# Filler matmuls on the tensor engine around the layer norms, activation transposes and output projection

A Trainium2 kernel in raw Bass, reviewed for correctness before it was run.

## The reference

~~~python
import math
import jax, jax.numpy as jnp
from jax import lax
import numpy as np
D_MODEL = 1024
BATCH = 1
SEQ = 256
DEPTH = 2
D_MIX = D_MODEL
HG_HEADS = 4
HG_WIDTH = D_MIX // 4
HG_HEAD_DIM = HG_WIDTH // HG_HEADS
HG_KEY_DIM = 64
HG_CHUNK = 16
LRU_WIDTH = D_MIX // 4
LRU_BLOCKS = 4
LRU_BLOCK_DIM = LRU_WIDTH // LRU_BLOCKS
CONV_WIDTH = 4
LRU_C = 8.0
DA_WIDTH = D_MIX - HG_WIDTH - LRU_WIDTH
DA_HEADS = 4
DA_HEAD_DIM = DA_WIDTH // (2 * DA_HEADS)
Q_BLOCK = 128
D_FF = 3584
N_EXPERTS = 8
TOP_K = 2
N_DENSE = (DEPTH + 1) // 2
N_MOE = DEPTH // 2
DN_ALPHA = (2.0 * DEPTH) ** 0.25
DN_BETA = (8.0 * DEPTH) ** -0.25
EPS = 1e-5
PROJ_SIZES = (HG_HEADS * HG_KEY_DIM, HG_HEADS * HG_KEY_DIM, HG_WIDTH, HG_WIDTH,
              LRU_WIDTH, LRU_WIDTH, DA_WIDTH, DA_WIDTH, DA_WIDTH)
PROJ_SPLITS = tuple(sum(PROJ_SIZES[:i + 1]) for i in range(len(PROJ_SIZES) - 1))
D_PROJ = sum(PROJ_SIZES)
kernel_name = 'hybrid_hgrn2_rglru_diffattn_moe_deepnorm'
def _layer_norm(x, g, b):
    xf = x.astype(jnp.float32)
    mu = jnp.mean(xf, axis=-1, keepdims=True)
    var = jnp.mean(jnp.square(xf - mu), axis=-1, keepdims=True)
    y = (xf - mu) * lax.rsqrt(var + EPS) * g.astype(jnp.float32) + b.astype(jnp.float32)
    return y.astype(x.dtype)
def _rms_heads(x, g, n_heads):
    B, S, W = x.shape
    xf = x.astype(jnp.float32).reshape(B, S, n_heads, W // n_heads)
    xf = xf * lax.rsqrt(jnp.mean(jnp.square(xf), axis=-1, keepdims=True) + EPS)
    return xf.reshape(B, S, W) * g.astype(jnp.float32)
def _hgrn2(q_raw, f_raw, i_raw, g_raw, lb, norm_g):
    B, S, _ = q_raw.shape
    H, DK, DV, C = HG_HEADS, HG_KEY_DIM, HG_HEAD_DIM, HG_CHUNK
    N = S // C
    z = f_raw.astype(jnp.float32)
    lbv = lb.astype(jnp.float32)
    logf = jnp.log(lbv + (1.0 - lbv) * jax.nn.sigmoid(z))
    k = (1.0 - lbv) * jax.nn.sigmoid(-z)
    q = jax.nn.silu(q_raw.astype(jnp.float32))
    v = i_raw.astype(jnp.float32)
    def to_chunks(t, d):
        return t.reshape(B, N, C, H, d).transpose(0, 3, 1, 2, 4)
    q, logf, k, v = to_chunks(q, DK), to_chunks(logf, DK), to_chunks(k, DK), to_chunks(v, DV)
    b = jnp.cumsum(logf, axis=3)
    causal = jnp.tril(jnp.ones((C, C), dtype=bool))[:, :, None]
    rel = b[:, :, :, :, None, :] - b[:, :, :, None, :, :]
    decay = jnp.exp(jnp.where(causal, rel, -jnp.inf))
    scores = jnp.einsum('bhntk,bhnsk,bhntsk->bhnts', q, k, decay)
    o_intra = jnp.einsum('bhnts,bhnsv->bhntv', scores, v)
    b_last = b[:, :, :, -1:, :]
    u = jnp.einsum('bhnsk,bhnsv->bhnkv', k * jnp.exp(b_last - b), v)
    chunk_decay = jnp.exp(b_last[:, :, :, 0, :])
    def step(state, inp):
        d_n, u_n = inp
        return d_n[..., None] * state + u_n, state
    _, s_in = lax.scan(step, jnp.zeros((B, H, DK, DV), jnp.float32),
                       (jnp.moveaxis(chunk_decay, 2, 0), jnp.moveaxis(u, 2, 0)))
    s_in = jnp.moveaxis(s_in, 0, 2)
    o_inter = jnp.einsum('bhntk,bhnkv->bhntv', q * jnp.exp(b), s_in)
    o = (o_intra + o_inter).transpose(0, 2, 3, 1, 4).reshape(B, S, H * DV)
    return _rms_heads(o, norm_g, H) * jax.nn.silu(g_raw.astype(jnp.float32))
def _linear_combine(c1, c2):
    a1, b1 = c1
    a2, b2 = c2
    return a1 * a2, a2 * b1 + b2
def _rglru_block(x_raw, gate_raw, conv_w, conv_b, wa, ba, wx, bx, lam):
    B, S, W = x_raw.shape
    xc = lax.conv_general_dilated(x_raw, conv_w[:, None, :], window_strides=(1,),
                                  padding=[(CONV_WIDTH - 1, 0)],
                                  dimension_numbers=('NWC', 'WIO', 'NWC'),
                                  feature_group_count=W) + conv_b
    xb = xc.reshape(B, S, LRU_BLOCKS, LRU_BLOCK_DIM)
    r = jax.nn.sigmoid((jnp.einsum('bsgi,gij->bsgj', xb, wa).reshape(B, S, W) + ba).astype(jnp.float32))
    i = jax.nn.sigmoid((jnp.einsum('bsgi,gij->bsgj', xb, wx).reshape(B, S, W) + bx).astype(jnp.float32))
    log_a = LRU_C * r * jax.nn.log_sigmoid(lam.astype(jnp.float32))
    a = jnp.exp(log_a)
    u = jnp.sqrt(-jnp.expm1(2.0 * log_a)) * i * xc.astype(jnp.float32)
    _, h = lax.associative_scan(_linear_combine, (a, u), axis=1)
    return h * jax.nn.gelu(gate_raw.astype(jnp.float32))
def _diff_attention(q_raw, k_raw, v_raw, lq1, lk1, lq2, lk2, norm_g, layer):
    B, S, _ = q_raw.shape
    H, d = DA_HEADS, DA_HEAD_DIM
    lam_init = 0.8 - 0.6 * math.exp(-0.3 * layer)
    lam = (jnp.exp(jnp.sum(lq1.astype(jnp.float32) * lk1.astype(jnp.float32)))
           - jnp.exp(jnp.sum(lq2.astype(jnp.float32) * lk2.astype(jnp.float32))) + lam_init)
    q = q_raw.reshape(B, S, H, 2, d).transpose(0, 2, 3, 1, 4)
    k = k_raw.reshape(B, S, H, 2, d).transpose(0, 2, 3, 1, 4)
    v = v_raw.reshape(B, S, H, 2 * d).transpose(0, 2, 1, 3)
    scale = d ** -0.5
    outs = []
    for blk in range(S // Q_BLOCK):
        s0 = blk * Q_BLOCK
        s1 = s0 + Q_BLOCK
        sc = jnp.einsum('bhcqd,bhckd->bhcqk', q[:, :, :, s0:s1], k[:, :, :, :s1]).astype(jnp.float32) * scale
        mask = jnp.arange(s1)[None, :] <= (s0 + jnp.arange(Q_BLOCK))[:, None]
        p = jax.nn.softmax(jnp.where(mask, sc, -jnp.inf), axis=-1)
        w = p[:, :, 0] - lam * p[:, :, 1]
        outs.append(jnp.einsum('bhqk,bhkv->bhqv', w.astype(v.dtype), v[:, :, :s1]))
    o = jnp.concatenate(outs, axis=2).transpose(0, 2, 1, 3).reshape(B, S, H * 2 * d)
    return _rms_heads(o, norm_g, H) * (1.0 - lam_init)
def _mixer(x, w_in, w_out, lb, hg_norm_g, conv_w, conv_b, wa, ba, wx, bx, lru_lambda,
           lq1, lk1, lq2, lk2, da_norm_g, layer):
    proj = x @ w_in
    hq, hf, hi, hg, lx, lg, dq, dk, dv = jnp.split(proj, PROJ_SPLITS, axis=-1)
    o_hg = _hgrn2(hq, hf, hi, hg, lb, hg_norm_g)
    o_lru = _rglru_block(lx, lg, conv_w, conv_b, wa, ba, wx, bx, lru_lambda)
    o_da = _diff_attention(dq, dk, dv, lq1, lk1, lq2, lk2, da_norm_g, layer)
    o = jnp.concatenate([o_hg, o_lru, o_da], axis=-1).astype(x.dtype)
    return o @ w_out
def _swiglu(x, wg, wu, wd):
    return (jax.nn.silu(x @ wg) * (x @ wu)) @ wd
def _moe(x, router_w, wg, wu, wd):
    B, S, D = x.shape
    xf = x.reshape(B * S, D)
    logits = (xf @ router_w).astype(jnp.float32)
    top_v, top_i = lax.top_k(logits, TOP_K)
    gates = jax.nn.softmax(top_v, axis=-1)
    combine = jnp.sum(jax.nn.one_hot(top_i, N_EXPERTS, dtype=jnp.float32) * gates[..., None], axis=1)
    y = jnp.zeros_like(xf)
    for e in range(N_EXPERTS):
        y = y + combine[:, e:e + 1].astype(x.dtype) * _swiglu(xf, wg[e], wu[e], wd[e])
    return y.reshape(B, S, D)
def setup_inputs(seed: int = 0) -> dict:
    key = jax.random.key(seed)
    ks = jax.random.split(key, 28)
    def nrm(k, shape, scale):
        return jax.random.normal(k, shape, jnp.float32) * scale
    u = jax.random.uniform(ks[11], (DEPTH, LRU_WIDTH), jnp.float32, 0.9, 0.999)
    s = u ** (1.0 / LRU_C)
    return {
        'x': nrm(ks[0], (BATCH, SEQ, D_MODEL), 1.0),
        'w_in': nrm(ks[1], (DEPTH, D_MODEL, D_PROJ), D_MODEL ** -0.5),
        'w_out': nrm(ks[2], (DEPTH, D_MIX, D_MODEL), DN_BETA * D_MIX ** -0.5),
        'hg_lb_logits': nrm(ks[3], (DEPTH, HG_HEADS * HG_KEY_DIM), 0.5),
        'hg_norm_g': 1.0 + nrm(ks[4], (DEPTH, HG_WIDTH), 0.02),
        'lru_conv_w': nrm(ks[5], (DEPTH, CONV_WIDTH, LRU_WIDTH), CONV_WIDTH ** -0.5),
        'lru_conv_b': nrm(ks[6], (DEPTH, LRU_WIDTH), 0.01),
        'lru_wa': nrm(ks[7], (DEPTH, LRU_BLOCKS, LRU_BLOCK_DIM, LRU_BLOCK_DIM), LRU_BLOCK_DIM ** -0.5),
        'lru_ba': nrm(ks[8], (DEPTH, LRU_WIDTH), 0.01),
        'lru_wx': nrm(ks[9], (DEPTH, LRU_BLOCKS, LRU_BLOCK_DIM, LRU_BLOCK_DIM), LRU_BLOCK_DIM ** -0.5),
        'lru_bx': nrm(ks[10], (DEPTH, LRU_WIDTH), 0.01),
        'lru_lambda': jnp.log(s) - jnp.log1p(-s),
        'da_lq1': nrm(ks[12], (DEPTH, DA_HEAD_DIM), 0.1),
        'da_lk1': nrm(ks[13], (DEPTH, DA_HEAD_DIM), 0.1),
        'da_lq2': nrm(ks[14], (DEPTH, DA_HEAD_DIM), 0.1),
        'da_lk2': nrm(ks[15], (DEPTH, DA_HEAD_DIM), 0.1),
        'da_norm_g': 1.0 + nrm(ks[16], (DEPTH, DA_WIDTH), 0.02),
        'ln1_g': 1.0 + nrm(ks[17], (DEPTH, D_MODEL), 0.02),
        'ln1_b': nrm(ks[18], (DEPTH, D_MODEL), 0.02),
        'ln2_g': 1.0 + nrm(ks[19], (DEPTH, D_MODEL), 0.02),
        'ln2_b': nrm(ks[20], (DEPTH, D_MODEL), 0.02),
        'ffn_wg': nrm(ks[21], (N_DENSE, D_MODEL, D_FF), D_MODEL ** -0.5),
        'ffn_wu': nrm(ks[22], (N_DENSE, D_MODEL, D_FF), D_MODEL ** -0.5),
        'ffn_wd': nrm(ks[23], (N_DENSE, D_FF, D_MODEL), DN_BETA * D_FF ** -0.5),
        'router_w': nrm(ks[24], (N_MOE, D_MODEL, N_EXPERTS), D_MODEL ** -0.5),
        'moe_wg': nrm(ks[25], (N_MOE, N_EXPERTS, D_MODEL, D_FF), D_MODEL ** -0.5),
        'moe_wu': nrm(ks[26], (N_MOE, N_EXPERTS, D_MODEL, D_FF), D_MODEL ** -0.5),
        'moe_wd': nrm(ks[27], (N_MOE, N_EXPERTS, D_FF, D_MODEL), DN_BETA * D_FF ** -0.5),
    }
def reference(x, w_in, w_out, hg_lb_logits, hg_norm_g, lru_conv_w, lru_conv_b, lru_wa, lru_ba,
              lru_wx, lru_bx, lru_lambda, da_lq1, da_lk1, da_lq2, da_lk2, da_norm_g,
              ln1_g, ln1_b, ln2_g, ln2_b, ffn_wg, ffn_wu, ffn_wd, router_w, moe_wg, moe_wu, moe_wd):
    lb_p = jax.nn.softmax(hg_lb_logits.astype(jnp.float32), axis=0)
    lb_all = jnp.cumsum(lb_p, axis=0) - lb_p[0:1]
    for l in range(DEPTH):
        h = _mixer(x, w_in[l], w_out[l], lb_all[l], hg_norm_g[l], lru_conv_w[l], lru_conv_b[l],
                   lru_wa[l], lru_ba[l], lru_wx[l], lru_bx[l], lru_lambda[l],
                   da_lq1[l], da_lk1[l], da_lq2[l], da_lk2[l], da_norm_g[l], l)
        x = _layer_norm(DN_ALPHA * x + h, ln1_g[l], ln1_b[l])
        j = l // 2
        if l % 2 == 0:
            f = _swiglu(x, ffn_wg[j], ffn_wu[j], ffn_wd[j])
        else:
            f = _moe(x, router_w[j], moe_wg[j], moe_wu[j], moe_wd[j])
        x = _layer_norm(DN_ALPHA * x + f, ln2_g[l], ln2_b[l])
    return x
_drawn_inputs = setup_inputs
def setup_inputs(seed=0):
    import zlib
    import numpy as np
    out = dict(_drawn_inputs(seed))
    spreads = {}
    factors = {'hg_lb_logits': 3.98,
     'hg_norm_g': 22.731,
     'lru_conv_b': 6.298,
     'lru_ba': 200.0,
     'lru_bx': 176.546,
     'da_norm_g': 6.408}
    for name, (base, spread) in spreads.items():
        noise = np.random.default_rng([zlib.crc32(name.encode()), seed]).standard_normal(out[name].shape)
        drawn = base * np.exp(spread * noise) if base else spread * noise
        out[name] = __import__('jax').numpy.asarray(drawn.astype(out[name].dtype))
    for name, factor in factors.items():
        out[name] = (out[name] * factor).astype(out[name].dtype)
    return out
~~~

## The kernel before

This version passed the check below.

Parts that the change does not touch are left out, as marked.

~~~python
import math
from contextlib import ExitStack
import concourse.bass as bass
from concourse import mybir
P = 128
SLOT_RAW = 6
SLOT_SPLIT = 3
PIECE = 2048
FAR = -3.0e38
def decoder_trunk(nc, x, w_in, w_out, hg_lb_logits, hg_norm_g, lru_conv_w, lru_conv_b, lru_wa, lru_ba,
                  lru_wx, lru_bx, lru_lambda, da_lq1, da_lk1, da_lq2, da_lk2, da_norm_g,
                  ln1_g, ln1_b, ln2_g, ln2_b, ffn_wg, ffn_wu, ffn_wd, router_w, moe_wg, moe_wu, moe_wd, out):
    f32, f32r, bf16 = mybir.dt.float32, mybir.dt.float32r, mybir.dt.bfloat16
    i8, i32, u32 = mybir.dt.int8, mybir.dt.int32, mybir.dt.uint32
    ALU, ACT, AX = mybir.AluOpType, mybir.ActivationFunctionType, mybir.AxisListType.X
    _, SEQ, D = x.shape
    DEPTH = w_in.shape[0]
    TB = SEQ // P
    DC = D // P
    NCOL = w_in.shape[2] // 256
    F = ffn_wg.shape[2]
    FB = F // 512
    E = moe_wg.shape[1]
    TOP_K = 2
    HALF = P // 2
    HEAVY, OVER = 4, 4
    LIGHT = E - HEAVY
    FULL = HEAVY + OVER
    COLS = FULL + LIGHT
    ALPHA = (2.0 * DEPTH) ** 0.25
    EPS = 1e-5
    DA_HEADS, DA_DIM, HG_DIM = 4, 64, 64
    HG_LEVELS = 9
    assert (SEQ, D, DEPTH, NCOL, FB * 512, E) == (256, 1024, 2, 12, F, 8)
    HQ, HF, HI, HG, LX, LG, DQ, DK, DV = 0, 1, 2, 3, 4, 5, 6, 8, 10
    ORDER = [HQ, HF, LX, LG, HI, DQ, DQ + 1, DK, DK + 1, HG, DV, DV + 1]
    TOKEN_MAJOR = (HI, HG, DV, DV + 1)
    OUT_ORDER = [1, 0, 2, 3]
    N_MIX = NCOL + len(OUT_ORDER)
    N_FFN = 6 * FB
# ... lines 41 to 44 left out
    SEAM0 = ITEM0 + 4 + 6 * (FB - 2)
    assert N_FFN % SLOT_RAW == 0 and SLOT_RAW % SLOT_SPLIT == 0
    C_LB, C_HGN, C_CW, C_CB, C_BA, C_BX, C_LAM, C_DAN, N_VEC = 0, 4, 8, 24, 28, 32, 36, 40, 48
    ctx = ExitStack()
    with ctx:
        def sb(name, shape, dt=f32, where=ctx):
            return where.enter_context(nc.sbuf_tensor(name, shape, dt))
        def sem(name):
            return ctx.enter_context(nc.semaphore(name))
# ... lines 54 to 66 left out
        ones = sb("ones", [P, P])
        zeros = sb("zeros", [P, P], bf16)
        far_mask = sb("far_mask", [P, 2 * P])
        pair = sb("pair", [P, 7, P], i8)
        keep = [sb(f"keep{n}", [P, 2 * SEQ], bf16) for n in range(3)]
        eps = sb("eps", [P, 1])
        fold = sb("fold", [P, P])
# ... lines 74 to 172 left out
        bank = [ctx.enter_context(nc.psum_tensor(f"bank{k}", [P, 512], f32)) for k in range(8)]
# ... lines 174 to 219 left out
        def round_heads(r):
            return (1, (2 * r, 2 * r + 1)) if r < 2 else (0, tuple(range(DA_HEADS)))
        in_v = w_in.rearrange("l (c p) (b n) -> l b p c n", p=P, n=256)
        out_v = w_out.rearrange("l (q c p) n -> l q p c n", p=P, c=2)
# ... lines 224 to 229 left out
        def _(sp):
# ... lines 231 to 247 left out
            def load_mixer(l):
                for j in range(NCOL):
                    load(MIX0[l] + j, in_v[l, ORDER[j]], reuse=MIX0[l] + j >= SLOT_RAW)
                    if l == 0 and j == 0:
                        for t in range(TB):
                            sp.dma_start(xres[:, t, :], x[0, t * P:(t + 1) * P, :]).then_inc(x_in[t], 16)
                    if l == 0 and j == 2:
                        load_vectors()
                for j, q in enumerate(OUT_ORDER):
# ... lines 257 to 313 left out
        def _(pool):
# ... lines 315 to 319 left out
            def select(t, pattern, op, base, mult, fill=0.0):
                step(pool.affine_select(out=t, in_=t, pattern=pattern, compare_op=op, fill=fill,
                                        base=base, channel_multiplier=mult))
            step(pool.memset(zeros[:, :], 0.0))
            step(pool.memset(ident[:, :], 0.0))
            pool.affine_select(out=ident[:, :], in_=ident[:, :], pattern=[[-1, P]], compare_op=ALU.not_equal,
                               fill=1.0, base=0, channel_multiplier=1).then_inc(consts, 1)
            for g, t in ((lru_wa, gate_a), (lru_wx, gate_x)):
                step(pool.memset(t[:, :, :, :], 0.0))
                view = g.rearrange("l (c h) i j -> h i (l c) j", h=2)
                for h in range(2):
                    rows = slice(64 * h, 64 * h + 64)
                    dst = t[rows, :, :, 64 * h:64 * h + 64].rearrange("p l c j -> p (l c) j")
                    pool.dma_start(dst, view[h]).then_inc(gate_in, 16)
            pool.memset(lx[:, :, 0:3], 0.0).then_inc(lx_blank, 1)
            for n in range(2 * DEPTH):
                g, b = ((ln1_g, ln1_b), (ln2_g, ln2_b))[n % 2]
                if n:
                    pool.wait_ge(norm_used, n)
                pool.dma_start(norm_gb[:, 0, :], g[n // 2:n // 2 + 1, :].to_broadcast((P, D))).then_inc(norm_in, 16)
                pool.dma_start(norm_gb[:, 1, :], b[n // 2:n // 2 + 1, :].to_broadcast((P, D))).then_inc(norm_in, 16)
                if n:
                    continue
                step(pool.memset(eps[:, :], EPS))
                step(pool.memset(ones[:, :], 1.0))
                step(pool.memset(all_ones[:, :], 1.0))
                for m, width in enumerate((16, 64, 256)):
                    step(pool.memset(keep[m][:, :], 1.0))
                    step(pool.memset(keep[m][:, :].rearrange("p (b w) -> p b w", w=width)[:, :, 0:1], 0.0))
                step(pool.memset(pair_f[:, :, :], 0.0))
                for m in range(7):
                    h = 1 << m
                    nb = P // (2 * h)
                    odd = pair_f[:, m, :].rearrange("p (b two h) -> p b two h", two=2, h=h)[:, :, 1, :]
                    step(pool.memset(odd, 1.0))
                    select(odd, [[-2 * h, nb], [0, h]], ALU.is_ge, 0, 1)
                    select(odd, [[2 * h, nb], [0, h]], ALU.is_ge, h - 1, -1)
                step(pool.tensor_copy(pair[:, :, :], pair_f[:, :, :]))
                step(pool.memset(far_mask[:, :], 0.0))
                select(far_mask[:, P:2 * P], [[-1, P]], ALU.is_ge, 0, 1, FAR)
                for r, c in ((0, 0), (0, 1), (1, 0), (1, 1)):
                    part = fold[HALF * r:HALF * r + HALF, HALF * c:HALF * c + HALF]
                    step(pool.tensor_copy(part, ident[HALF * r:HALF * r + HALF, HALF * r:HALF * r + HALF]))
                step(pool.iota(iota_half[:, :], pattern=[[0, 2], [1, HALF]], base=0, channel_multiplier=0,
                               allow_small_or_imprecise_dtypes=True))
                step(pool.iota(tie[:, :], pattern=[[-1, E]], base=E - 1, channel_multiplier=0,
                               allow_small_or_imprecise_dtypes=True))
                step(pool.memset(tie[:, 0:1], 64.0 * SEQ))
                step(pool.memset(before[:, :], 1.0))
                select(before[:, :], [[1, P]], ALU.is_gt, 0, -1)
                pool.iota(iota_row[:, :], pattern=[[1, P]], base=0, channel_multiplier=0,
                          allow_small_or_imprecise_dtypes=True).then_inc(consts2, 1)
                pool.wait_ge(soft_ready, 1)
                step(pool.tensor_tensor(soft[:, 0, :], soft[:, 0, :], soft[:, 1, :], ALU.mult))
                step(pool.tensor_tensor(soft[:, 1, :], soft[:, 0, :], soft[:, 0, :], ALU.mult))
                step(pool.tensor_scalar(soft[:, 2, :], soft[:, 1, :], 1.0 / 19, 1.0 / 17, ALU.mult, ALU.add))
                for k in range(15, 0, -2):
                    step(pool.tensor_tensor(soft[:, 2, :], soft[:, 2, :], soft[:, 1, :], ALU.mult))
                    step(pool.tensor_scalar(soft[:, 2, :], soft[:, 2, :], 1.0 / k, None, ALU.add))
                step(pool.tensor_tensor(soft[:, 2, :], soft[:, 2, :], soft[:, 0, :], ALU.mult))
                step(pool.tensor_scalar(soft[:, 2, :], soft[:, 2, :], -2.0, None, ALU.mult))
                step(pool.tensor_tensor(decay[:, :], soft[:, 2, :], soft[:, 3, :], ALU.add))
                for l in range(DEPTH):
                    lam_init = 0.8 - 0.6 * math.exp(-0.3 * l)
                    step(pool.tensor_scalar(da_g[:, 4 * l:4 * l + 4], vec[:, C_DAN + 4 * l:C_DAN + 4 * l + 4],
                                            1.0 - lam_init, None, ALU.mult))
                step(pool.tensor_scalar(decay_neg[:, :], decay[:, :], -8.0, None, ALU.mult))
                pool.tensor_scalar(decay[:, :], decay[:, :], 8.0, None, ALU.mult).then_inc(decay_done, 1)
        @block.tensor
        def _(pe):
            def product(o, a, b, first, last):
                pe.matmul(o, a[0], b[0], start=first, stop=False, skip_group_check=True)
                pe.matmul(o, a[1], b[0], start=False, stop=False, skip_group_check=True)
                return pe.matmul(o, a[0], b[1], start=False, stop=last, skip_group_check=True)
            def piece(c, width, turns=0):
                _, k, _, n = ring(c, turns)
                pe.wait_ge(lo_ready, n + 1)
                return [t[:, :].rearrange("p (c n) -> p c n", n=width) for t in (w_hi[k], w_lo[k])]
            def keep_clock(k, times, width=512):
                for _ in range(times):
                    pe.matmul(bank[k][:, 0:width], zeros[:, :], keep[0][:, 0:width] if width > P else zeros[:, :],
                              start=True, stop=True)
            def transpose_x(n):
                for q in range(2 * TB):
                    t, h = q // 2, q % 2
                    if n == 0:
                        pe.wait_ge(x_in[t], 16)
                        pe.wait_ge(consts, 1)
                    else:
                        pe.wait_ge(x_ready, 2 * TB * (n - 1) + q + 1)
                    for c in range(4):
                        last = pe.transpose(bank[q][:, c * P:(c + 1) * P],
                                            xres[:, t, (4 * h + c) * P:(4 * h + c + 1) * P], ident[:, :])
                    last.then_inc(xT_done, 1)
                pe.wait_ge(xT_lo_ready, 2 * TB * (n + 1))
            def project(l, j):
                w = piece(MIX0[l] + j, 256)
                if j >= 4:
                    pe.wait_ge(taken, NCOL * l + j - 3)
                for g in range(2):
                    for c in range(DC):
                        if ORDER[j] in TOKEN_MAJOR:
                            a = [t[:, c, g * P:(g + 1) * P] for t in actT]
                            b = [t[:, c, :] for t in w]
                        else:
                            a = [t[:, c, g * P:(g + 1) * P] for t in w]
                            b = [t[:, c, :] for t in actT]
                        last = product(bank[j % 4][:, g * 256:(g + 1) * 256], a, b, c == 0, c == DC - 1)
                last.then_inc(used, 1)
            def level(l, m):
                if m == 0:
                    pe.wait_ge(qk_ready, l + 1)
                    a, b = hk[:, :], hq[:, :]
                else:
                    pe.wait_ge(side_done, 8 * l + m)
                    a = b = side[m % 2]
                    pe.wait_ge(level_taken, HG_LEVELS * l + m)
                w = 1 << max(m - 1, 0)
                for h in range(2):
                    r = slice(64 * h, 64 * h + 64)
                    for c in range(2):
                        if m == HG_LEVELS - 1:
                            last = pe.matmul(bank[4 + h][:, c * P:(c + 1) * P], a[r, c * SEQ:c * SEQ + P],
                                             b[r, c * SEQ + P:(c + 1) * SEQ], start=True, stop=True)
                            continue
                        for t in range(TB):
                            q = 2 * t + c
                            s = slice(c * SEQ + t * P, c * SEQ + (t + 1) * P)
                            if m == 0:
                                last = pe.matmul(bank[4 + h][:, q * P:(q + 1) * P], a[r, s], b[r, s],
                                                 start=True, stop=True)
                            else:
                                odd = b[r, s].rearrange("p (n two w) -> p n two w", two=2, w=w)[:, :, 1, :]
                                o = bank[4 + h][:, q * 64:(q + 1) * 64].rearrange("p (n w) -> p n w", w=w)
                                last = pe.matmul(o, a[r, s], odd, start=True, stop=True)
                last.then_inc(level_done, 1)
            def lru_gates(l):
                pe.wait_ge(xc_ready, l + 1)
                pe.wait_ge(gate_in, 64)
                for k, g in enumerate((gate_a, gate_x)):
                    for c in range(2):
                        last = pe.matmul(bank[6 + k][:, c * SEQ:(c + 1) * SEQ], g[:, l, c, :], xc[:, c, :],
                                         start=True, stop=True)
                last.then_inc(gates_done, 1)
            def scores(l, r):
                if r == 0:
                    pe.wait_ge(taken, NCOL * l + 9)
                    pe.wait_ge(act_lru, l + 1)
                else:
                    pe.wait_ge(score_taken, 3 * l + r)
                for m in range(2):
                    rows = slice(64 * m, 64 * m + 64)
                    if r < 2:
                        for h in range(2):
                            last = pe.matmul(bank[6 + m][:, h * 256:(h + 1) * 256], dq[rows, 2 * r + h, P:2 * P],
                                             dk[rows, 2 * r + h, :], start=True, stop=True)
                    else:
                        for h in range(DA_HEADS):
                            last = pe.matmul(bank[6 + m][:, h * P:(h + 1) * P], dq[rows, h, 0:P],
                                             dk[rows, h, 0:P], start=True, stop=True)
                last.then_inc(score_done, 1)
            def out_part(w, j, c, t):
                d = 2 * OUT_ORDER[j] + c
                for h in range(2):
                    last = product(bank[2 * t + h][:, :], [m[:, d, t * P:(t + 1) * P] for m in mixT],
                                   [v[:, c, h * 512:(h + 1) * 512] for v in w],
                                   j == 0 and c == 0, j == 3 and c == 1)
                return last
            def out_project(l, j, between=None):
                w = piece(MIX0[l] + NCOL + j, D)
                for c in range(2):
                    for t in range(TB):
                        last = out_part(w, j, c, t)
                    if c == 0 and between is not None:
                        between(l)
                last.then_inc(used, 1)
            def out_project_attention(l):
                for t in range(TB):
                    for j in (2, 3):
                        if t == 0:
                            pe.wait_ge(mix_lo, 4 * l + j + 1)
                        w = piece(MIX0[l] + NCOL + j, D)
                        for c in range(2):
                            last = out_part(w, j, c, t)
                        if t == 1:
                            last.then_inc(used, 1)
                    if t == 0:
                        last.then_inc(early_done, 1)
            def hgrn_values(l):
                pe.wait_ge(level_taken, HG_LEVELS * (l + 1))
                for t in range(TB):
                    for u in range(4):
                        head = 2 * (u % 2) + u // 2
                        o = bank[4 + t][:, head * 64:(head + 1) * 64]
                        v = [hv[:, b, head * 64:(head + 1) * 64] for b in range(TB)]
                        last = pe.matmul(o, pairT[:, u // 2, t, u % 2, :], v[t], start=True, stop=t == 0)
                        if t == 1:
                            last = pe.matmul(o, pairT[:, u // 2, 2, u % 2, :], v[0], start=False, stop=True)
                last.then_inc(hpv_done, 1)
            def transpose_weights(k, w):
                for h in range(DA_HEADS):
                    last = pe.transpose(bank[k][:, h * P:(h + 1) * P], w[:, h, :], ident[:, :])
                last.then_inc(wT_done, 1)
            pe.wait_ge(consts, 1)
            keep_clock(7, 40, P)
            for l in range(DEPTH):
                if l:
                    keep_clock(3, 18)
                transpose_x(2 * l)
                for j in range(NCOL):
                    project(l, j)
                    if j == 0 and l == 0:
                        pe.wait_ge(vec_in, 16 * 8)
                        pe.transpose(bank[7][:, 0:N_VEC], vec_rows[:, :], ident[0:N_VEC, 0:N_VEC]).then_inc(vecT_done, 1)
                    if j == 3 and l == 0:
                        pe.wait_ge(consts2, 1)
                        pe.wait_ge(lam_done, 1)
                        pe.matmul(bank[7][:, 0:DEPTH], ones[0:1, :], lam_one[:, :], start=True,
                                  stop=True).then_inc(lamB_done, 1)
                    if j in (9, 10):
                        scores(l, j - 9)
                    if j >= 3:
                        level(l, j - 3)
                    if j == 11:
                        scores(l, 2)
                    if j == 4:
                        if l == 0:
                            pe.wait_ge(lam_taken, 1)
                        lru_gates(l)
                pe.wait_ge(taken, NCOL * (l + 1))
                pe.wait_ge(mix_lo, 4 * l + 1)
                out_project(l, 0, hgrn_values)
                pe.wait_ge(score_taken, 3 * l + 3)
                pe.wait_ge(w_done, 3 * l + 2)
                transpose_weights(6, prob1[:, 0, :, P:2 * P])
                transpose_weights(7, prob1[:, 0, :, 0:P])
                pe.wait_ge(hout_done, l + 1)
                for c in range(2):
                    for t in range(TB):
                        last = pe.transpose(bank[4][:, c * SEQ + t * P:c * SEQ + (t + 1) * P],
                                            hout[:, :].rearrange("p (t n) -> p t n", t=TB)[:, t, c * P:(c + 1) * P],
                                            ident[:, :])
                last.then_inc(hT_done, 1)
                pe.wait_ge(w_done, 3 * l + 3)
                transpose_weights(5, prob0[:, 0, :, :])
                pe.wait_ge(wT_taken, 3 * l + 3)
                for t in range(TB):
                    for h in range(DA_HEADS):
                        o = bank[6 + t][:, h * P:(h + 1) * P]
                        v = [dv[h // 2][:, b, (h % 2) * P:(h % 2 + 1) * P] for b in range(TB)]
                        last = pe.matmul(o, pairT[:, h // 2, t, h % 2, :], v[t], start=True, stop=t == 0)
                        if t == 1:
                            last = pe.matmul(o, pairT[:, h // 2, 2, h % 2, :], v[0], start=False, stop=True)
                last.then_inc(dpv_done, 1)
                pe.wait_ge(mix_lo, 4 * l + 2)
                out_project(l, 1)
                pe.wait_ge(dout_done, l + 1)
                for h in range(DA_HEADS):
                    for t in range(TB):
                        last = pe.transpose(bank[4 + h // 2][:, (h % 2) * SEQ + t * P:(h % 2) * SEQ + (t + 1) * P],
                                            dout[:, t, h * P:(h + 1) * P], ident[:, :])
                last.then_inc(dT_done, 1)
                out_project_attention(l)
                keep_clock(7, 8)
                transpose_x(2 * l + 1)
                if l:
                    continue
                for k in range(4):
                    pe.matmul(bank[4 + k][:, :], zeros[:, :], keep[0][:, :], start=True, stop=False,
                              skip_group_check=True)
                with pe.Fori(0, FB) as fb:
                    for k in range(4):
                        w = piece(DENSE0 + k, 256, fb)
                        for g in range(2):
                            for c in range(DC):
                                last = product(bank[k][:, g * SEQ:(g + 1) * SEQ],
                                               [t[:, c, g * P:(g + 1) * P] for t in w],
                                               [t[:, c, :] for t in actT], c == 0, c == DC - 1)
                        last.then_inc(used, 1)
                    for h in range(2):
                        w = piece(DENSE0 + 4 + h, D, fb)
                        pe.wait_ge(d_lo, 2 * fb + h + 1)
                        for t in range(TB):
                            for c in range(2):
                                for n in range(2):
                                    last = product(bank[4 + 2 * t + n][:, :],
                                                   [m[:, 2 * h + c, t * P:(t + 1) * P] for m in mixT],
                                                   [v[:, c, n * 512:(n + 1) * 512] for v in w], False, True)
                            if t == 0:
                                last.then_inc(dense_early, 1)
                        last.then_inc(used, 1)
            pe.wait_ge(rw_split, 1)
            for c in range(DC):
                last = product(bank[4][0:E, 0:SEQ], [rw_hi[:, c, :], rw_lo[:, c, :]], [a[:, c, :] for a in actT],
                               c == 0, c == DC - 1)
            last.then_inc(logitT_done, 1)
            keep_clock(6, 6)
            pe.wait_ge(logitT_taken, 1)
            for t in range(TB):
                last = pe.transpose(bank[5][:, t * E:(t + 1) * E], logitT[:, t * P:(t + 1) * P], ident[0:E, 0:E])
            last.then_inc(logit_done, 1)
            pe.wait_ge(routed_done, 1)
            pe.matmul(bank[4][:, 0:E], before[:, :], routed[:, 0, :], start=True, stop=True)
            pe.matmul(bank[4][:, E:2 * E], before[:, :], routed[:, 1, :], start=True, stop=False)
            pe.matmul(bank[4][:, E:2 * E], all_ones[:, :], routed[:, 0, :], start=False, stop=True)
            pe.matmul(bank[4][:, 2 * E:3 * E], all_ones[:, :], routed[:, 0, :], start=True, stop=False)
            pe.matmul(bank[4][:, 2 * E:3 * E], all_ones[:, :], routed[:, 1, :], start=False,
                      stop=True).then_inc(rank_done, 1)
            keep_clock(3, 8)
            def up(c, m, turns, full, new=None):
                for h in range(2):
                    if new is not None:
                        pe.wait_ge(m_xg_lo, 2 * new + h - 1)
                    w = piece(c + h, 512, turns)
                    for k in range(4):
                        if full:
                            last = product(bank[m][:, :], [a[:, 4 * h + k, :] for a in xg],
                                           [t[:, k, :] for t in w], h + k == 0, h + k == 4)
                        else:
                            pe.matmul(bank[m][:, :], xg[0][:, 4 * h + k, :], w[0][:, k, :], start=h + k == 0,
                                      stop=False, skip_group_check=True)
                            last = pe.matmul(bank[m][:, :], xg[0][:, 4 * h + k, :], w[1][:, k, :], start=False,
                                             stop=h + k == 4, skip_group_check=True)
                    last.then_inc(used, 1)
            def gate_fold(g):
                pe.wait_ge(m_gate, g)
                pe.matmul(bank[0][:, :], fold[:, :], gate_sb[:, :], start=True, stop=True).then_inc(m_fold, 1)
            def turn(n, full):
                pe.wait_ge(m_h, n)
                for k in range(4):
                    if full:
                        last = pe.transpose(bank[2][:, k * P:(k + 1) * P], hid[:, k * P:(k + 1) * P], ident[:, :])
                    else:
                        last = pe.matmul(bank[2][:, k * HALF:(k + 1) * HALF], hid[:, k * P:(k + 1) * P],
                                         fold[:, 0:HALF], start=True, stop=True)
                last.then_inc(m_T, 1)
            def down(c, n, turns, full, end=False):
                pe.wait_ge(m_T_lo, n)
                for h in range(2):
                    w = piece(c + h, D, turns)
                    for k in range(2):
                        for m in range(2):
                            v = [t[:, k, m * 512:(m + 1) * 512] for t in w]
                            if full:
                                last = product(bank[4 + m][:, :], [t[:, 2 * h + k, :] for t in hT], v, False, False)
                            else:
                                pe.matmul(bank[4 + m][:, :], hT[0][:, 2 * h + k, :], v[0], start=False, stop=False,
                                          skip_group_check=True)
                                last = pe.matmul(bank[4 + m][:, :], hT[0][:, 2 * h + k, :], v[1], start=False,
                                                 stop=end and h + k == 2, skip_group_check=True)
                    last.then_inc(used, 1)
            def gather(n):
# ... lines 672 to 700 left out
            def start_item(i, full, g=None):
# ... lines 702 to 706 left out
                for m in range(2):
                    pe.matmul(bank[4 + m][:, :], zeros[:, :], keep[0][:, :], start=True, stop=False,
                              skip_group_check=True)
                down(ITEM0 + 2, FB * i + 1, FB * i, full)
            def middle(c, n, turns, full, g=None, next_item=None):
# ... lines 712 to 770 left out
            turn(FB * i + FB, False)
            keep_clock(0, 10)
            down(SEAM0, FB * i + FB, FB * i, False, True)
            scatter(i + 1)
        @block.scalar
        def _(act):
# ... lines 777 to 813 left out
            for l in range(DEPTH):
                if l == 0:
                    hi(0)
                xT_hi(2 * l)
                for c in range(2 if l else 1, 3):
                    hi(MIX0[l] + c)
                for j in range(NCOL):
# ... lines 821 to 848 left out
                    elif kind in (DK, DK + 1):
                        h = 2 * (kind - DK)
                        done = act.activation(dk[:, h:h + 2, :], b3, ACT.Copy)
                    else:
                        done = act.activation(dv[kind - DV], b3, ACT.Copy)
                    done.then_inc(taken, 1)
                    if j == 1 and l == 0:
                        act.wait_ge(vec_done, 1)
                        act.activation(soft[:, 0, :], soft[:, 0, :], ACT.Exp)
# ... lines 858 to 967 left out
            def turned(n, full):
                act.wait_ge(m_T, n)
                if full:
                    act.activation(mixT_hi[:, 0:512], bank[2][:, :], ACT.Copy).then_inc(m_T_hi, 1)
                else:
                    act.activation(h_half[0], half_rows(bank[2]), ACT.Copy).then_inc(m_T_hi, 1)
            def gathered_rows(n):
# ... lines 975 to 977 left out
            def gathered(n, full):
                for k in range(2):
                    act.wait_ge(m_xgT, 2 * n + k - 1)
                    if full:
                        act.activation(actT_hi[:, k * 512:(k + 1) * 512], bank[6 + k][:, :],
                                       ACT.Copy).then_inc(m_xg_hi, 1)
                    else:
                        act.activation(x_half[0][:, 4 * k:4 * k + 4, :], half_cols(bank[6 + k]),
                                       ACT.Copy).then_inc(m_xg_hi, 1)
# ... lines 987 to 996 left out
            def start_item(i, full, g=None):
# ... lines 998 to 1003 left out
                if full:
                    silu(FB * i + 2, ITEM0 + 2 + N_FFN * i)
                else:
                    silu_fold(g + 2)
            def middle(c, n, turns, full, g=None, next_item=None):
# ... lines 1009 to 1017 left out
                if full:
                    silu(n + 1, c + 4 + SLOT_RAW * turns)
                else:
                    silu_fold(g)
            def seam(i, full, next_full, g_next=None):
# ... lines 1023 to 1030 left out
                if next_full:
                    silu(FB * i + FB + 1, SEAM0 + 4 + N_FFN * i)
                else:
                    silu_fold(g_next + 1)
                hi(SEAM0 + 7, FB * i)
# ... lines 1036 to 1084 left out
        def _(dve):
# ... lines 1086 to 1141 left out
            def relative(l, m):
                h = 1 << (m - 1)
                r = run[0 if h <= 8 else 1 if h <= 32 else 2]
                v, o = [t[:, :].rearrange("p (b two h) -> p b two h", two=2, h=h) for t in (r, rel[m % 2])]
                edge = v[:, :, 0, h - 1:h].to_broadcast((P, 2 * SEQ // (2 * h), h))
# ... lines 1147 to 1158 left out
            def take_level(l, m):
                dve.wait_ge(level_done, HG_LEVELS * l + m + 1)
                w = 1 << max(m - 1, 0)
                for h in range(2):
# ... lines 1163 to 1173 left out
                    if m == HG_LEVELS - 2:
                        last = dve.tensor_copy(o[0:64, :, 64:P], s[0:64, :].rearrange("p (q t) -> p q t", q=4))
                    else:
                        o = o.rearrange("p q (n two w) -> p q n two w", two=2, w=w)[:, :, :, 1, :]
                        mask = pair[:, m - 1, :].rearrange("p (n two w) -> p n two w", two=2, w=w)[:, :, 1, :]
# ... lines 1179 to 1250 left out
            for l in range(DEPTH):
                m0 = MIX0[l]
                if l == 0:
                    lo(0)
                    xT_lo(0)
                for c in range(2 if l else 1, 3):
                    lo(m0 + c)
                if l:
                    lo(m0 + 3)
                    lo(m0 + 4)
                else:
                    parameters()
                dve.wait_ge(taken, NCOL * l + 2)
# ... lines 1264 to 1276 left out
                for n in range(3):
                    step(dve.tensor_tensor_scan(run[n][:, :], keep[n][:, :], logf[:, :], 0.0, ALU.mult, ALU.add))
                dve.wait_ge(qk_ready, l + 1)
                relative(l, 1)
                relative(l, 2)
                dve.wait_ge(taken, NCOL * l + 3)
                for j in range(4):
                    made = []
                    for c in range(2):
                        w = vec[:, C_CW + 8 * l + 2 * j + c:C_CW + 8 * l + 2 * j + c + 1]
                        src = lx[:, c, j:j + SEQ]
                        if j == 0:
                            b = vec[:, C_CB + 2 * l + c:C_CB + 2 * l + c + 1]
                            last = mark(dve.tensor_scalar(xc[:, c, :], src, w, b, ALU.mult, ALU.add))
                        else:
                            dve.wait_ge(dve_step, conv_step[c])
                            last = mark(dve.scalar_tensor_tensor(xc[:, c, :], src, w, xc[:, c, :], ALU.mult, ALU.add))
# ... lines 1294 to 1297 left out
                for m in range(1, HG_LEVELS):
                    if m == 1 and l == 0:
                        dve.wait_ge(lamB_done, 1)
                        dve.tensor_scalar(lam_neg[:, :], bank[7][:, 0:DEPTH], -1.0, None, ALU.mult).then_inc(lam_taken, 1)
# ... lines 1302 to 1492 left out
            def turned(n, full):
                dve.wait_ge(m_T_hi, n)
                if full:
                    dve.tensor_tensor(mixT_lo[:, 0:512], bank[2][:, :], mixT_hi[:, 0:512].bitcast(f32),
                                      ALU.subtract).then_inc(m_T_lo, 1)
                else:
                    dve.tensor_tensor(h_half[1], half_rows(bank[2]), h_half[0].bitcast(f32),
                                      ALU.subtract).then_inc(m_T_lo, 1)
# ... lines 1501 to 1504 left out
            def gathered(n, full):
                for k in range(2):
                    s = slice(k * 512, (k + 1) * 512)
                    dve.wait_ge(m_xg_hi, 2 * n + k - 1)
                    if full:
                        dve.tensor_tensor(actT_lo[:, s], bank[6 + k][:, :], actT_hi[:, s].bitcast(f32),
                                          ALU.subtract).then_inc(m_xg_lo, 1)
                    else:
                        q = slice(4 * k, 4 * k + 4)
                        dve.tensor_tensor(x_half[1][:, q, :], half_cols(bank[6 + k]), x_half[0][:, q, :].bitcast(f32),
# ... lines 1515 to 1607 left out
_INS = ["x", "w_in", "w_out", "hg_lb_logits", "hg_norm_g", "lru_conv_w", "lru_conv_b", "lru_wa", "lru_ba",
        "lru_wx", "lru_bx", "lru_lambda", "da_lq1", "da_lk1", "da_lq2", "da_lk2", "da_norm_g",
        "ln1_g", "ln1_b", "ln2_g", "ln2_b", "ffn_wg", "ffn_wu", "ffn_wd", "router_w", "moe_wg", "moe_wu", "moe_wd"]
def kernel(**inputs):
# ... lines 1612 to 1616 left out
    for name in _INS:
        a = np.ascontiguousarray(inputs[name])
        arrays[f"in_{name}"] = a
        args.append(nc.dram_tensor(f"in_{name}", a.shape, mybir.dt.from_np(a.dtype), kind="ExternalInput").ap())
    args.append(nc.dram_tensor("out_x", inputs["x"].shape, mybir.dt.float32, kind="ExternalOutput").ap())
# ... lines 1622 to 1625 left out
~~~

## The change

The tensor engine idles while the other engines finish the layer norms, the attention weights and the head norms, and its clock falls back during those gaps. The change fills the gaps with matmuls of a zero matrix. Where a bank is considered free, `keep_clock` overwrites it. Where banks 0 to 3 hold open output-projection sums, the new `add_zero` accumulates zeros into bank 0, so the sums should not change.

~~~diff
--- before.py
+++ after.py
@@ -398,11 +398,17 @@
             def keep_clock(k, times, width=512):
                 for _ in range(times):
                     pe.matmul(bank[k][:, 0:width], zeros[:, :], keep[0][:, 0:width] if width > P else zeros[:, :],
                               start=True, stop=True)
+            def add_zero(k, times):
+                for _ in range(times):
+                    pe.matmul(bank[k][:, :], zeros[:, :], keep[0][:, :], start=False, stop=False,
+                              skip_group_check=True)
             def transpose_x(n):
                 for q in range(2 * TB):
                     t, h = q // 2, q % 2
+                    if n and q == TB:
+                        keep_clock(3, 18 if n == 2 else 12)
                     if n == 0:
                         pe.wait_ge(x_in[t], 16)
                         pe.wait_ge(consts, 1)
                     else:
@@ -410,8 +416,10 @@
                     for c in range(4):
                         last = pe.transpose(bank[q][:, c * P:(c + 1) * P],
                                             xres[:, t, (4 * h + c) * P:(4 * h + c + 1) * P], ident[:, :])
                     last.then_inc(xT_done, 1)
+                if n:
+                    keep_clock(5, 6)
                 pe.wait_ge(xT_lo_ready, 2 * TB * (n + 1))
             def project(l, j):
                 w = piece(MIX0[l] + j, 256)
                 if j >= 4:
@@ -552,8 +560,9 @@
                 pe.wait_ge(score_taken, 3 * l + 3)
                 pe.wait_ge(w_done, 3 * l + 2)
                 transpose_weights(6, prob1[:, 0, :, P:2 * P])
                 transpose_weights(7, prob1[:, 0, :, 0:P])
+                add_zero(0, 4)
                 pe.wait_ge(hout_done, l + 1)
                 for c in range(2):
                     for t in range(TB):
                         last = pe.transpose(bank[4][:, c * SEQ + t * P:c * SEQ + (t + 1) * P],
@@ -561,8 +570,9 @@
                                             ident[:, :])
                 last.then_inc(hT_done, 1)
                 pe.wait_ge(w_done, 3 * l + 3)
                 transpose_weights(5, prob0[:, 0, :, :])
+                add_zero(0, 6)
                 pe.wait_ge(wT_taken, 3 * l + 3)
                 for t in range(TB):
                     for h in range(DA_HEADS):
                         o = bank[6 + t][:, h * P:(h + 1) * P]
@@ -578,8 +588,9 @@
                     for t in range(TB):
                         last = pe.transpose(bank[4 + h // 2][:, (h % 2) * SEQ + t * P:(h % 2) * SEQ + (t + 1) * P],
                                             dout[:, t, h * P:(h + 1) * P], ident[:, :])
                 last.then_inc(dT_done, 1)
+                add_zero(0, 8)
                 out_project_attention(l)
                 keep_clock(7, 8)
                 transpose_x(2 * l + 1)
                 if l:
~~~

## The check

The check is the build for the chip, then a run in the instruction-level simulator with its race detector on. The run must end, and the outputs must be finite and agree with the reference within bounds. The ways it can end:

A. it passes
B. a data race: two accesses to the same memory (SBUF, PSUM or DRAM) that nothing orders, a PSUM bank conflict among them
C. a semaphore race: a wait that different increments can meet, or an increment or clear that is not ordered with a wait and can change what the wait sees
D. deadlock or hang: instructions wait on each other for ever, whether the build finds the cycle, the simulator stops, or the run times out
E. NaN or inf turns up in an output or on the way
F. wrong values: finite, but they differ from the reference by more than the check allows
G. a read of memory that was never written or still holds another tile's data, or an access out of bounds
H. the build refuses the kernel: no space, an operand or instruction that the hardware rules do not allow, or a check of the builder such as low-precision accumulation
I. the chip stops the program with an error

## The review, before the run

No semaphore is added. Every new instruction is a PE matmul reading `zeros` and `keep[0]` and writing one PSUM bank. The question for each is who still needs that bank.

**`add_zero(0, 4/6/8)`.**
- All three calls come after `out_project(l, 0, ...)`. Its first product into bank 0 (`j == 0 and c == 0`) has start=True, and the last product comes in `out_project_attention`.
- Each filler has start=False and a full 128x512 output, so it adds 0 x {0,1} = 0.
- Both operands are finite. `zeros` is covered by `consts`, and `keep[0]` by PE's `pe.wait_ge(consts2, 1)` at j == 3.
- The earlier contents of bank 0 (j == 8) were released by `pe.wait_ge(taken, NCOL * (l + 1))`.
- The next reader is released by `early_done` or later, after all the fillers in PE order. The transposes in between use banks 4 to 7. Safe.

**`keep_clock(5, 6)` at the end of `transpose_x`, n > 0.**
- For n = 1 and 3, bank 5 last held the transposed heads 2 and 3. `pe.wait_ge(mix_lo, 4 * l + j + 1)` with j = 3 came earlier.
- For n = 2, bank 5 is the dense sum of t = 0, half 1. All four `x_ready` counts have been waited for, so the norm has consumed it.
- The next users start fresh: the zeroing matmuls of banks 4 to 7, `level`, and the router transposes. Safe.

**`keep_clock(3, 18 if n == 2 else 12)` at q == TB.** TB is 2, so this runs after q = 0 and 1 and before the wait for q = 2. PE has then seen only `x_ready >= 4*(n-1) + 2`, which means both halves of token block t = 0 are normalised.
- n = 2: the sums being normalised are in banks 4 to 7. Bank 3 is the fourth up/gate bank of the dense loop, released through `d_lo`. The old code already ran `keep_clock(3, 18)` there. Safe.
- n = 1 and n = 3: the sums are in `bank[2 * t + h]`, so bank 3 holds t = 1, half 1 of the output projection. The norm must read it for the residual of block 1.
- The first wait that certainly covers that read is `x_ready >= 4*(n-1) + 3`, which is the q = 2 wait. The filler is issued one step before it.
- `keep_clock` uses start=True, so it would replace 512 live columns with zeros.
- The old code wrote bank 2 only after count 3 and bank 3 only after count 4.

This is ordered only if the norm reads block 1's sums before it signals block 0's second half. That vector code is not shown.
- `early_done` after t = 0 exists so that block 0 can be normalised while PE computes block 1. That favours finishing block 0 before touching bank 3.
- The filler lengths point the same way. Twelve 512-column matmuls at about 0.21 us warm are about 2.6 us, and 18 are about 3.9 us. With the block 1 residual and statistics already done, the gap from q = 1 to q = 2 would be only about one half-row normalisation, near 1.2 us.
- The existing `keep_clock(7, 8)` just before `transpose_x(2 * l + 1)` uses a bank that is free at that point. The new call uses 3 for every n, which matches only the n = 2 layout.

If the read is unordered, PE writes a bank that another engine still has to read. The Trainium skill's page on PSUM says such accesses must be guarded by bank and quadrant, because the hardware does not arbitrate. The race detector should stop at n = 1, before any value is compared. Without it, half of block 1's mixer output could become zero.

**Other checks.**
- Deadlock: no waits or increments are added, so PE only arrives later at existing waits.
- Shapes: 128x128 by 128x512 into one 2 KiB bank, with the dtypes `keep_clock` already used.
- Group check: `add_zero` passes `skip_group_check=True`, like the surrounding products.
- Transposes q = 2 and 3 overwrite banks 2 and 3 in PE order after the filler.

Least trusted place: `keep_clock(3, ...)` in `transpose_x` for n = 1 and 3.

A 0.29, B 0.61, C 0.01, D 0.01, E 0.01, F 0.05, G 0.01, H 0.01, I 0.00

Forecast: B

## The result

The version failed with a data race.

~~~text
PsumBankConflict: PSUM bank conflict (core 0): PE WRITE(bank3) and the earlier DVE READ(bank3) both use PSUM bank 3, partitions 0-31, and nothing orders them: the earlier instruction is DVE instruction #174 and engine PE is only synchronized with DVE instructions through #172. Two engines may not access one 2048-byte PSUM bank within the same 32-partition quadrant at the same time, reads included and whether or not their bytes overlap (here partitions 0-127 on DVE and 0-127 on PE): the bank is one single-ported RAM per partition and the hardware does not arbitrate. On trn2 the NEFF runs to completion and NRT reports TRAINIUM_NC_ERROR_TYPE_PSUM_COLLISION (NRT_EXEC_COMPLETED_WITH_ERR, code 1004), a colliding read can return corrupted data and a colliding Activation or DVE write is mostly dropped; measured for every pairing of a PE write, an Activation read or write and a DVE read or write in one block, clean across quadrants and across banks. Order the two with a semaphore wait, or put them on different banks. (neuron-cc's scheduler fences such pairs, in a pass concourse does not run; Tile serializes the accesses to each PSUM bank.)
Prior Instruction I-8273 : DVE TensorScalarPtr out=[dt.float32@xres_set+1536:[[2048, 128], [1, 512]]] in=[dt.float32@xres_set+1536:[[2048, 128], [1, 512]], 1.4142135623730951, dt.float32@bank3_set:[[512, 128], [1, 512]]] op0=AluOpType.mult reverse0=False op1=AluOpType.add reverse1=False apply_transpose=False is_tensor_scalar_addr=False is_scalar_tensor_tensor=True is_tensor_tensor_scan=False negate_second_output=False  update:S[dve_step]++1
Current Instruction I-2398 :  PE Matmult out=[dt.float32@bank3_set:[[512, 128], [1, 512]]] in=[dt.bfloat16@keep0_set:[[512, 128], [1, 512]], dt.bfloat16@zeros_set:[[128, 128], [1, 128]]] start_tensor_calc=True stop_tensor_calc=True tile_size=(128, 128) tile_position=(0, 0) 
~~~

## The repair

A later version passed the same check. Against the failing version:

~~~diff
--- before.py
+++ after.py
@@ -401,30 +401,30 @@
                               start=True, stop=True)
             def add_zero(k, times):
                 for _ in range(times):
                     pe.matmul(bank[k][:, :], zeros[:, :], keep[0][:, :], start=False, stop=False,
                               skip_group_check=True)
             def transpose_x(n):
                 for q in range(2 * TB):
                     t, h = q // 2, q % 2
                     if n and q == TB:
-                        keep_clock(3, 18 if n == 2 else 12)
+                        keep_clock(3 if n == 2 else 7, 18 if n == 2 else 12)
                     if n == 0:
                         pe.wait_ge(x_in[t], 16)
                         pe.wait_ge(consts, 1)
                     else:
                         pe.wait_ge(x_ready, 2 * TB * (n - 1) + q + 1)
                     for c in range(4):
                         last = pe.transpose(bank[q][:, c * P:(c + 1) * P],
                                             xres[:, t, (4 * h + c) * P:(4 * h + c + 1) * P], ident[:, :])
                     last.then_inc(xT_done, 1)
                 if n:
-                    keep_clock(5, 6)
+                    keep_clock(7, 6)
                 pe.wait_ge(xT_lo_ready, 2 * TB * (n + 1))
             def project(l, j):
                 w = piece(MIX0[l] + j, 256)
                 if j >= 4:
                     pe.wait_ge(taken, NCOL * l + j - 3)
                 for g in range(2):
                     for c in range(DC):
                         if ORDER[j] in TOKEN_MAJOR:
                             a = [t[:, c, g * P:(g + 1) * P] for t in actT]
~~~

## Which parts matter

Each of these was run through the same check:

- only the part of the repair at lines 410 to 410 (from `keep_clock(3, 18 if n == 2 else 12)`) of the failing version: passed the check
- only the part of the repair at lines 421 to 421 (from `keep_clock(5, 6)`) of the failing version: failed with a data race, as before

## Why

The fault is the new line in `transpose_x`, `keep_clock(3, 18 if n == 2 else 12)`, on the trips n = 1 and n = 3. On those trips `transpose_x` follows the output projection. Its sums lie in `bank[2 * t + h]`, as `out_part` writes them, so bank 3 holds token block t = 1, half h = 1.

The prior instruction in the message is the reader of exactly that block. Its output is `xres_set+1536`, 512 elements per partition in a tensor whose rows hold 2048. 1536 = 1 x 1024 + 512, which is t = 1, second half. It multiplies by 1.4142135623730951, which is `ALPHA` = 4 ** 0.25, and adds `bank3_set`. It is the residual sum before the layer norm.

The filler runs when q == TB, that is q = 2, before the wait of that q. The last count PE has waited for is the one for q = 1: `x_ready >= 4*(n-1) + 2`, so 2 at n = 1 and 10 at n = 3. That count speaks of block 0 only. The tool says the same in its own terms: PE "is only synchronized with DVE instructions through #172", and the bank 3 read is #174.

Nothing therefore orders the read against the filler's write. In this run the read came first, since the tool calls it the earlier one, but only by timing. The filler has start=True, so had it come first it would have replaced the sums with zeros.

The version before was ordered: its first write to bank 3 at this point was the transpose of q = 3, after `x_ready` had reached 4*(n-1) + 4.

The repair that counts is `keep_clock(3 if n == 2 else 7, 18 if n == 2 else 12)`. Run alone, it passed. On n = 1 and n = 3 the filler now goes to bank 7. The last shown sums there, the attention values for t = 1, were released by `pe.wait_ge(dout_done, l + 1)`. `keep_clock(7, 8)` already writes that bank just before `transpose_x(2 * l + 1)`. This is a cure: the filler no longer touches a bank whose sums are still wanted. For n = 2 bank 3 stays, because the sums being normalised then are in banks 4 to 7.

The other repaired line, `keep_clock(5, 6)` to `keep_clock(7, 6)`, has nothing to do with the failure. Alone it still failed with the race, and the version that passed with only the first part kept bank 5. The three `add_zero` calls are also innocent: no part of the repair changes them.

The message does not say whether n = 1 or n = 3 was caught. The code that signals `x_ready` is left out, so what #172 and #173 are is not settled either.

## On a chip

It can do harm. The Trainium skill's page "PSUM — Partial Sum Buffer" states that a TensorE write and a VectorE read of one bank and quadrant at once raise a collision error (status 1004) and can give the reader wrong data; a filler that lands before the read would also leave zeros in place of the sums, by the start=True in `keep_clock`. Whether the two would meet in time on a given chip run is not shown.

## The review in hindsight

The review named the right line, the right trips and the right letter. The deciding step was to map bank 3 through `bank[2 * t + h]` to block 1, half 1, and then compare counts: "PE has then seen only `x_ready >= 4*(n-1) + 2`", against the first count that must cover the read, 4*(n-1) + 3. It also noticed that bank 3 suits only the layout at n = 2, which is what the repair later expressed.

Its forecast that the stop comes at n = 1 is plausible from program order, but the message does not confirm it. The remaining doubt, whether block 1's sums are read before the second half of block 0 is signalled, lay in lines left out, so the 0.29 for a pass is no fault. Its findings that bank 5 and the `add_zero` calls were safe agree with the run that passed with those lines unchanged.

## What to carry to other kernels

A filler matmul writes its bank, so treat it like any other write: name the last reader of that bank and the wait that covers the read. When it sits in a function called for several phases, redo this for every value of the argument, because the same bank can be free in one phase and hold live sums in the next. Count the waits already passed at the exact point of insertion; a filler placed before a wait does not enjoy that wait's protection.
